# A change to a kernel

A Trainium2 kernel in raw Bass. Each change is traced through the code before it is run; then its result is given, and at the end why.

## The inputs

From the reference program:

~~~python
D_MODEL = 1024
BATCH = 1
SEQ = 1024
DEPTH = 2
DEC_BATCH = 8
DEC_SEQ = 4
PAST_LEN = 8192
PAGE_SIZE = 128
MIX_W = D_MODEL
N_MIXERS = 4
BRANCH_W = MIX_W // N_MIXERS
S5_CH = 16
S5_GROUPS = BRANCH_W // S5_CH
S5_STATE = 64
HGRN_HEADS = 4
HGRN_DK = 64
HGRN_DV = BRANCH_W // HGRN_HEADS
MLSTM_HEADS = 4
MLSTM_DH = BRANCH_W // MLSTM_HEADS
RET_HEADS = 4
RET_DK = 32
RET_DV = BRANCH_W // RET_HEADS
ROPE_BASE = 10000.0
CHUNK = 64
EPS = 1e-6
LOGI_PAD = -1e30
PROJ_SIZES = (
    BRANCH_W, BRANCH_W,
    HGRN_HEADS * HGRN_DK, HGRN_HEADS * HGRN_DK, BRANCH_W, BRANCH_W,
    BRANCH_W, BRANCH_W, BRANCH_W, BRANCH_W, MLSTM_HEADS, MLSTM_HEADS, BRANCH_W,
    RET_HEADS * RET_DK, RET_HEADS * RET_DK, BRANCH_W, BRANCH_W,
)
D_IN = sum(PROJ_SIZES)
kernel_name = 'hymba_style_s5_hgrn2_mlstm_retnet_step'
~~~

The reference program's inputs, by name, type and shape:

~~~text
x_prompt: float32 [1, 1024, 1024]
x_sample: float32 [8, 4, 1024]
state_s5_re: float32 [2, 8, 16, 64]
state_s5_im: float32 [2, 8, 16, 64]
state_hgrn: float32 [2, 8, 4, 64, 64]
state_mlstm_C: float32 [2, 8, 4, 64, 64]
state_mlstm_n: float32 [2, 8, 4, 64]
state_mlstm_m: float32 [2, 8, 4]
state_ret: float32 [2, 8, 4, 32, 64]
norm_w: float32 [2, 1024]
w_in: float32 [2, 1024, 3592]
w_out: float32 [2, 1024, 1024]
final_norm_w: float32 [1024]
s5_lambda_re: float32 [2, 16, 64]
s5_lambda_im: float32 [2, 16, 64]
s5_B_re: float32 [2, 16, 64, 16]
s5_B_im: float32 [2, 16, 64, 16]
s5_C_re: float32 [2, 16, 16, 64]
s5_C_im: float32 [2, 16, 16, 64]
s5_D: float32 [2, 256]
s5_log_dt: float32 [2, 16]
s5_w_glu: float32 [2, 256, 256]
hgrn_lb_logits: float32 [2, 256]
mlstm_b_i: float32 [2, 4]
mlstm_b_f: float32 [2, 4]
~~~

## The kernel

This version passes the check below. Parts that the changes do not touch are left out, as marked.

~~~python
from contextlib import ExitStack
import numpy as np
import concourse.bass as bass
from concourse import mybir
F32 = mybir.dt.float32
F32R = mybir.dt.float32r
U8 = mybir.dt.uint8
ALU = mybir.AluOpType
ACT = mybir.ActivationFunctionType
AX = mybir.AxisListType.X
P = 128
D = 1024
KT = D // P
SEQ, DEPTH, NB, DSEQ = 1024, 2, 8, 4
PAST = 8192
HALF = SEQ // 2
TS = NB * DSEQ
W = HALF + TS
# ... lines 19 to 24 left out
BLOCKS = [
    ("hg_f", 768, 256, "ch", "a"), ("hg_i", 1024, 256, "tok", "a"),
    ("hg_q", 512, 256, "ch", "av"), ("hg_g", 1280, 256, "tok", "av"),
    ("ml_ifg", 2560, 264, "tok", "av"),
    ("ml_q", 1536, 256, "ch", "a"), ("ml_k", 1792, 256, "ch", "a"),
# ... lines 30 to 34 left out
class Signal:
    def __init__(self, nc, ctx, name, keys, unit=1):
        self.sem = ctx.enter_context(nc.semaphore(name))
        self.name, self.unit, self.fired, self.keys = name, unit, set(), list(keys)
        self.value = {k: unit * (i + 1) for i, k in enumerate(self.keys)}
# ... lines 40 to 43 left out
    def at(self, key):
        return self.sem, self.value[key]
# ... lines 46 to 53 left out
class Bank:
# ... lines 55 to 58 left out
    def claim(self, pe, key):
        i = self.full.keys.index(key)
        if i:
            pe.wait_ge(*self.free.at(self.full.keys[i - 1]))
def pieces_of_block(n, name):
    odd = n % 2
    kinds = ([(j, m) for j in range(2) for m in range(1 + odd)] if BLOCK[name][3] == "ch"
             else [(t,) for t in [NCH] * odd + list(range(NCH))])
    return [(n, name) + k for k in kinds]
def weave(a, b):
    def groups(steps):
        out = []
        for x in steps:
            if out and (x[0][0] in ("final", "prenorm") or x[1] in ("A0", "AX", "A1", "P", "Q", "N", "u", "store", "e2", "e3", "b", "va", "vb", "wa", "wb") or x[1] is None or isinstance(x[1], tuple) and x[1][0] == "take"):
# ... lines 73 to 86 left out
def placed(stage, n, a, b, usual):
    if (stage, n) not in PLACES:
        return usual
    out, i = [], 0
    for x, k in zip(b, PLACES[stage, n]):
        out += a[i:k] + [x]
        i = k
    return out + a[i:]
def spread(a, b):
    at = [i for i, x in enumerate(a) if isinstance(x[1], tuple) and x[1][0] != "take"]
    out = []
    for i, x in enumerate(a):
        out.append(x)
        out += [y for j, y in enumerate(b) if at[j * len(at) // len(b)] == i]
    return out
def long_piece(k):
    return BLOCK[k[1]][3] == "ch" and k[0] % 2 == 0
def make_plan(parts):
    passes = range(2 * DEPTH)
    def project(n, br, after=None):
        out, late = [], []
        for b in BLOCKS:
            if b[0][:2] == br and br in parts:
                ks = pieces_of_block(n, b[0])
                for k in ks:
                    out += [(("proj", n, b[0]), ("mm", k))] + late
                    if long_piece(k):
                        out += [(("proj", n, b[0]), ("mm2", k))]
                    late = [(("proj", n, b[0]), ("take", k))]
                late += (after or {}).get(b[0], [])
        return out + late
    def mix(n, br):
        if br not in parts:
# ... lines 120 to 146 left out
    def norm(n):
        out = []
        for t in range(NCH + n % 2):
            ahead = [t + 1] if n == 0 else [NCH] if t == 1 else []
            out += [(("prenorm", n), u) for u in ([0] if n == t == 0 else []) + ahead if u < NCH + n % 2]
            out.append((("norm", n), t))
        return out
    def with_rows(half, n):
        at = (1, 2, 3, 6)
        out, i = [], 0
        for x in half:
            out.append(x)
            if isinstance(x[1], tuple) and x[1][0] != "take":
                if i in at:
                    out.append((("prenorm", n), at.index(i)))
                i += 1
        return out
    def outs(n):
        return [(("out", n), (n, b, t)) for b in range(4) for t in range(NCH + n % 2)]
    def s5set(l):
        return [(("s5set", l), x) for x in ("e", "e2", "e3", "b", "va", "vb", "wa", "wb") + SET_PIECES + ("s",)] if "s5" in parts else []
    def s5(n, stages):
        return [(("s5", n), x) for x in stages] if "s5" in parts else []
    def s5_beside(n):
        todo = project(n + 1, "hg")
        out = s5(n, "w")
        def upto(name, count):
            while todo and count:
                count -= todo[0][1][0] != "take" and todo[0][0][2] == name
                out.append(todo.pop(0))
        upto("hg_f", 4)
        upto("hg_i", 3 if n % 2 == 0 else 4)
        out.append((("hgpre", n + 1), "a"))
        out.append((("hgpre", n + 1), None))
        out.extend(s5(n, "y"))
        upto("hg_q", 1)
        out.extend(s5(n, "s"))
        upto("hg_q", 2)
        out.extend(s5(n, "g"))
# ... lines 186 to 200 stand in the diff
        if n % 2:
# ... lines 202 to 208 stand in the diff
            pre = [(("mlpre", n), None)] * ("ml" in parts)
            plan += placed("hg", n, head[:i] + pre + head[i:], b, woven[:k] + pre + woven[k:])
        plan += [(("mlpre", n), "store")] if "ml" in parts else []
        beside = project(n, "rt")
        for t in range(NCH) if n + 1 not in passes and beside else ():
            k = beside.index((("proj", n, "rt_v"), ("mm", (n, "rt_v", t))))
            beside.insert(k + 1, (("final",), t))
        plan += placed("ml", n, mix(n, "ml"), beside, weave(mix(n, "ml"), beside))
        half = project(n, "s5", {"s5_x": s5(n, "u")})
        if n + 1 in passes:
            b = with_rows(half, n + 1) + norm(n + 1)
            plan += placed("rt", n, mix(n, "rt"), b, weave(mix(n, "rt"), b))
            b = s5(n, "w") + [(("hgpre", n + 1), x) for x in ("a", None)] + s5(n, "ysgz")
            plan += placed("s5", n, project(n + 1, "hg"), b, s5_beside(n))
            head = mix(n + 1, "hg")
            filler, rest = outs(n), s5set(1) if n == 0 else []
            if rest:
                filler = spread(filler[:13], rest[:8]) + filler[13:14] + rest[8:10] + filler[14:15] + rest[10:12] + filler[15:] + rest[12:]
        else:
            done = [(("final",), t) for t in range(2 * NCH + 1)]
            a = [(("last",), (0,) + k) for k in LAST_ORDER]
            m = mix(n, "rt")
            k = m.index((("rt", n, NCH), "I")) if m else 0
            plan += placed("rt", n, m[:k], half + a[:6], weave(m[:k], half + a[:6]))
            a += [(("last",), (1, b, t)) for t in range(NCH + 1) for b in range(4)]
            usual = s5(n, "w") + a[6:9] + s5(n, ["w2"]) + a[9:12] + s5(n, ["w3"]) + a[12:14] + m[k:k + 1] + s5(n, "y") + a[14:17] + m[k + 1:] + s5(n, "s")
            usual += s5(n, "g") + a[17:20] + s5(n, ["g2"]) + a[20:23] + s5(n, ["g3", "zp"]) + a[23:29] + s5(n, "z") + a[29:]
            b = s5(n, ["w", "w2", "w3"]) + m[k:k + 1] + s5(n, "y") + m[k + 1:] + s5(n, ["s", "g", "g2", "g3", "zp", "z"])
            plan += placed("s5", n, a[6:], b, usual)
            for t in range(NCH + 2):
# ... lines 239 to 245 stand in the diff
    ("hg", 1): (3, 3, 3, 3, 8, 8, 8, 8, 8, 11, 11, 11, 16, 16, 16, 16, 16, 17, 17, 17, 17, 20, 20, 25, 25, 25, 26, 26, 29, 29, 29, 34, 34, 34, 34, 34, 35, 35, 35, 35, 38, 38, 38, 38, 38, 38, 38, 41, 41, 41, 41, 42, 42, 42, 42, 42, 42, 43, 43, 43, 43, 43, 43, 45, 45, 45, 45, 46, 46, 46, 46, 46, 46, 47, 47, 47, 47, 47),
    ("ml", 1): (1, 3, 3, 4, 4, 5, 5, 7, 7, 9, 9, 11, 11, 12, 12, 13, 13, 15, 15, 17, 17, 18, 18, 20, 20, 21, 21, 21),
    ("rt", 1): (1, 3, 3, 3, 4, 4, 4, 7, 7, 7, 8, 8, 8, 11, 11, 12, 12, 12, 13, 13, 13, 16, 17, 20, 21),
    ("s5", 1): (0, 12, 12, 12, 14, 16, 22),
    ("hg", 2): (3, 3, 3, 3, 8, 8, 8, 11, 11, 11, 16, 16, 16, 17, 17, 17, 20, 20, 20, 25, 25, 25, 25, 26, 26, 26, 26, 26, 26, 29, 29, 29, 29, 32, 32, 32, 32, 32, 33, 33, 33, 33, 33, 36, 36, 36, 36, 36, 36, 37, 37, 37, 37, 37, 37, 37),
    ("ml", 2): (1, 3, 4, 4, 5, 7, 7, 8, 8, 9, 9, 11, 11, 12, 12, 13, 13, 15, 15, 16, 16, 16),
    ("rt", 2): (1, 1, 1, 3, 4, 4, 4, 4, 5, 5, 5, 7, 8, 8, 8, 9, 9, 10, 10, 10, 11, 15, 16),
    ("s5", 2): (0, 13, 13, 13, 19, 22, 28),
    ("hg", 3): (3, 3, 3, 8, 8, 11, 11, 16, 16, 17, 17, 20, 20, 25, 25, 25, 26, 27, 27, 29, 29, 29, 29, 34, 34, 34, 34, 34, 35, 35, 35, 35, 38, 38, 38, 38, 41, 41, 41, 41, 41, 41, 42, 42, 42, 42, 43, 43, 43, 43, 45, 45, 45, 45, 46, 46, 46, 46, 47, 47, 47, 47, 47),
    ("ml", 3): (1, 3, 3, 4, 4, 5, 5, 7, 7, 9, 9, 9, 11, 11, 11, 12, 12, 12, 13, 13, 13, 15, 15, 17, 17, 17, 17, 20, 20, 20, 21, 21),
    ("rt", 3): (1, 1, 1, 3, 3, 4, 4, 8, 8, 8, 12, 12, 13, 13, 13, 13, 13, 13, 13, 13, 15, 16, 17),
    ("s5", 3): (1, 4, 6, 8, 10, 10, 10, 10, 10, 11, 11, 12, 15, 19, 21),
}
SET_PIECES = ("t0", "t1", "t2", "t3", "k0", "k1")
LAST_ORDER = [(b, t) for b in (0, 1) for t in range(3)] + [(b, t) for b in (0, 1) for t in (3, 4)] + [(b, t) for b in (2, 3) for t in range(NCH + 1)]
LEVELS = [64, 32, 16, 8, 4, 2, 1]
NL = len(LEVELS)
SLEV = [2, 1]
DLEV = [16, 8, 4, 2, 1]
DB = 32
CONST = {}
def constants():
    p = np.arange(P)[:, None]
    t = np.arange(P)[None, :]
    same = (np.arange(TS)[:, None] // DSEQ == np.arange(TS)[None, :] // DSEQ)
    tri = np.arange(TS)[None, :] >= np.arange(TS)[:, None]
    first = np.ones(W + TS, np.float32)
    first[0:HALF:CH] = 0
    first[HALF::DSEQ] = 0
    parts = {
        "ident": np.eye(P),
        "reset": np.broadcast_to(first, (P, W + TS)),
# ... lines 278 to 287 left out
    at, cols = 0, []
    for k, a in parts.items():
# ... lines 290 to 313 left out
def trunk_kernel(nc, inp, out, parts=("hg", "ml", "rt", "s5")):
    plan = make_plan(parts)
    ctx = ExitStack()
    with ctx:
        def sb(name, shape, dt=F32):
            return ctx.enter_context(nc.sbuf_tensor(name, shape, dt))
        def signal(name, keys, unit=1):
            return Signal(nc, ctx, name, keys, unit)
# ... lines 322 to 329 left out
        steps = list(dict.fromkeys(s for s, _ in plan))
        norm_tiles = [(s[1], t) for s in steps if s[0] == "norm" for t in tiles_of(s[1])]
# ... lines 332 to 335 left out
        pieces = [part[1] for s, part in plan if s[0] == "proj" and part[0] == "mm"]
        out_pieces = [k for s in steps if s[0] == "out" for k in outs_of(s[1])]
        w_loads, proj_uses = [], []
        for s, part in plan:
            if s[0] == "norm":
                proj_uses += [("norm", s[1], part, g) for g in range(2)]
            elif s[0] == "proj" and part[0] == "mm":
                if part[1] == pieces_of_block(*s[1:])[0]:
# ... lines 344 to 349 left out
            elif s[0] == "s5set" and part in SET_PIECES:
# ... lines 351 to 360 left out
        mixes = [s for s in steps if s[0] in ("hg", "ml", "rt")]
# ... lines 362 to 371 left out
        for s, part in plan:
            odd = s[0] not in ("final", "last") and s[1] % 2
            if s[0] == "s5set" and part == "e":
# ... lines 375 to 392 left out
            elif s in mixes and part == "B0":
                aux_keys.append(s + ("turn",))
                score_keys.append(s + (0,))
            elif s in mixes and part == "C":
# ... lines 397 to 399 left out
            elif s in mixes and part == "S":
                score_keys.append(s + ("su",))
            elif s in mixes and part == "D":
                aux_keys.append(s + ("mixed",))
        samples = [m for m in mixes if m[2] == NCH]
# ... lines 405 to 407 left out
        outb = Bank(nc, ctx, "outb", mixes, psum[:, 5, :])
# ... lines 409 to 425 left out
        mixT = sb("mixT", [P, 10, W])
# ... lines 427 to 434 left out
        rs = sb("rs", [P, 4])
        ST = sb("ST", [P, 4, CH])
        STs = sb("STs", [TS, 4, TS])
        kT = sb("kT", [P, 256])
        y = sb("y", [P, 4, 64])
        ex = sb("ex", [P, 512])
        small = sb("small", [P, 64])
        sst = sb("sst", [P, 2, NB, 65])
        S_hg = sb("S_hg", [P, 2, 64])
        S_ml = sb("S_ml", [P, 2, 65])
        S_rt = sb("S_rt", [P, 64])
        QE = sb("QE", [P, NL, 2, CH])
        hq2 = sb("hq2", [P, 2, 2 * W])
        D32 = sb("D32", [P, 4, DB])
        hdec = sb("hdec", [P, 2, 2, NB])
        lb = sb("lb", [P, 8])
        gb = sb("gb", [4, 8])
        m0 = sb("m0", [4, NB])
        mp = sb("mp", [4, NCH])
        class Carve:
            def __init__(self, name, size):
                self.t, self.at, self.size, self.name = sb(name, [P, size]), 0, size, name
            def take(self, *shape, rows=P):
                n = int(np.prod(shape))
                v = self.t[0:rows, self.at:self.at + n]
                self.at += n
                assert self.at <= self.size, (self.name, self.at)
                if len(shape) > 1:
# ... lines 463 to 469 stand in the diff
        hv, hgate = R1.take(5, 256), R1.take(5, 256)
        at = R1.at
        E = R1.take(10, 2 * CH)
        R1.at = at
        hf, hu = R1.take(2 * W), R1.take(2 * W)
        R1.at = 0
        rq, rk = R1.take(4, W), R1.take(W)
        rv, rgate = R1.take(5, 256), R1.take(5, 256)
        at = R1.at
        rtab, rtmp = R1.take(4, W), R1.take(2, HALF)
# ... lines 480 to 491 stand in the diff
        cV, cW = R2.take(2, 8, 9, 16), R2.take(2, 8, 8, 16)
        cE = R2.take(2, 8, 64)
        at = R2.at
        ct = [R2.take(8 * 9 * 16) for _ in range(2)]
        R2.at = at
        cWT = R2.take(8, 2, P)
        cK = cW.rearrange("p r q s c -> p (r q s c)")[0:16, :].rearrange("p (g x) -> p g x", g=16)
        R2.at = 0
        ux, U = R2.take(2, W), R2.take(16, 72)
        sG = R2.take(2, 8, 64)
        at = R2.at
        sX, sE = R2.take(2, 8, 65), R2.take(2, 8, 64)
        R2.at = at
        yT = R2.take(2, W)
        R2.at = at + 8 * 65 * 2 + 1024
        sMx = R2.take(16 * P)
        sWT, sT = sMx.rearrange("p (q r x) -> p q r x", q=8, r=2), sMx.rearrange("p (g x) -> p g x", g=16)
        at = R2.at
        sV = R2.take(2, 8, P)
        R2.at = at
        stmp = [R2.take(8, 64) for _ in range(2)]
        R2.at = at
        yg = R2.take(2, W)
        R2.at = at + 2048
        wglu = R2.take(2, 256)
        sX0 = R2.take(2, 8, NB)
        sXf = R2.take(2, NB, 8)
# ... lines 519 to 560 left out
        gate_of = {"hg": hgate, "rt": rgate, "ml": mgate}
# ... lines 562 to 585 left out
        nw_in = signal("nw_in", [s[1] for s in steps if s[0] == "norm"] + ["final"], 16)
# ... lines 587 to 613 left out
        ml_clear = signal("ml_clear", range(2 * DEPTH))
# ... lines 615 to 623 left out
        hg_mixes = [m for m in mixes if m[0] == "hg"]
        ml_mixes = [m for m in mixes if m[0] == "ml"]
# ... lines 626 to 636 left out
        st_done = signal("st_done", [m for m in mixes if m[0] != "hg"])
        mv_done = signal("mv_done", mixes)
        rs_done = signal("rs_done", mixes)
        y_done = signal("y_done", mixes)
# ... lines 641 to 648 left out
        last_prompt = [m for m in mixes if m[1] % 2 and m[2] == NCH - 1]
# ... lines 650 to 653 left out
        s5sets = [s for s in steps if s[0] == "s5set"]
# ... lines 655 to 659 left out
        set_zero = signal("set_zero", [(t, l) for t in range(1, 8) for l in range(DEPTH)], 16)
# ... lines 661 to 685 left out
        def gate_moves(k, ps, at, ln):
            name, lo = k[1], th_at[k][0]
            if BLOCK[name][3] == "tok":
                return [(src, gate_of[name[:2]][0:ln, at, c], th_flat[0:ln, lo + c.start:lo + c.stop])
                        for src, c in columns(k, *((8, 264) if name == "ml_ifg" else (0, 256)))]
# ... lines 691 to 694 left out
        def before(keys, key, back=1):
            i = keys.index(key)
            return keys[i - back] if i >= back else None
        def slot_before(k):
            return before([q for q in all_tiles if tslot[q] == tslot[k]], k)
        sums = [("final", t) if s[0] == "final" else (s[1], t) for s, t in plan if s[0] in ("prenorm", "final")]
        tables = [(s[1], part) if s[0] == "prenorm" else part[1] for s, part in plan
                  if s[0] == "prenorm" or s[0] == "proj" and part[0] == "take" and part[1] in th_keys]
        def split_after(s, part):
            if s[0] == "norm":
                return part == 1 and s[1] == 0
            i = None
            if s[0] == "proj" and part == ("mm", pieces_of_block(*s[1:])[0]):
# ... lines 708 to 717 left out
        def by_chunk(buf, j, at, ln, rows=slice(0, P)):
# ... lines 719 to 733 left out
        def _(sp):
            def load_x(k):
# ... lines 736 to 741 left out
                if prev is not None:
                    if prev in final_tiles:
                        sp.wait_ge(*y_out[tslot[prev]].at(prev))
                    else:
                        sp.wait_ge(*PB[bank_of[("norm",) + prev + (1,)]].full.at(("norm",) + prev + (1,)))
# ... lines 747 to 749 left out
                mls = [m for m in mixes if m[0] == "ml" and m[1] == n - 1] if tslot[k] == 3 else []
# ... lines 751 to 786 left out
            for s, part in plan:
                if s[0] == "s5set" and part == "e":
# ... lines 789 to 797 left out
                    for t in range(1, 8) if l == 0 else ():
                        z = mixT[0:16, :, :].rearrange("p k w -> p (k w)")[:, 0:16 * 16 * t].rearrange("p (g x) -> p g x", g=16)
                        for ll in range(DEPTH):
                            sp.dma_start(Tm[ll][:, 112 - 16 * t:128 - 16 * t, 0:16 * t].rearrange("g c x -> c g x"), z).then_inc(*set_zero.inc((t, ll)))
                elif s[0] == "s5set" and part == "s":
# ... lines 803 to 815 left out
                elif s[0] == "s5" and part == "u":
# ... lines 817 to 820 left out
                    if n % 2 == 0:
                        sp.wait_ge(*set_out.at(("s5set", l, 10)))
                        sp.wait_ge(*set_zero.at(set_zero.keys[-1]))
                    mls = [m for m in mixes if m[0] == "ml" and m[1] == n]
# ... lines 825 to 836 left out
                    if n == 2 * DEPTH - 1:
                        done = [m for m in mixes if m[0] == "rt" and m[1] == n and m[2] < NCH]
# ... lines 839 to 849 left out
                elif s[0] == "s5" and part == "w" and s[1] == 2 * DEPTH - 1:
                    done = [m for m in mixes if m[0] == "rt" and m[1] == s[1] and m[2] < NCH]
# ... lines 852 to 874 left out
                elif s[0] == "norm":
# ... lines 876 to 880 left out
                elif s[0] == "proj" and part == ("mm", pieces_of_block(*s[1:])[0]):
# ... lines 882 to 891 left out
                    if s[2] == "ml_ifg" and n % 2:
# ... lines 893 to 901 left out
                    if s[2] == "rt_qk":
# ... lines 903 to 905 left out
                        else:
                            sp.wait_ge(*PB[bank_of[("norm", n, tiles_of(n)[-1], 1)]].full.at(("norm", n, tiles_of(n)[-1], 1)))
# ... lines 908 to 994 left out
            for sgl in [*y_out, tail_out, ss_out, ps_out, m_out, s5_out]:
                if sgl.fired:
                    sp.wait_ge(*sgl.at(sgl.keys[-1]))
        @block.gpsimd
        def _(pool):
# ... lines 1000 to 1024 left out
            for s, part in plan:
# ... lines 1026 to 1029 left out
                if s in mixes and part == "N":
# ... lines 1031 to 1040 left out
        def _(act):
# ... lines 1042 to 1089 left out
            nc.scalar.activation(param_rows[0:16, 2, :].rearrange("p (a x) -> p a x", a=2), dt_pairs.rearrange("p (a o) -> p a o", o=1).broadcast_to([16, 2, 64]),
                                 ACT.Copy).then_inc(*dt_rows.inc("wide"))
            act.wait_ge(*aux.full.at(("params", -1)))
            nc.scalar.activation(lb[:, 0:4], aux.t[:, 48:52], ACT.Copy).then_inc(*params.inc("lb"))
            nc.scalar.activation(s5v[:, 0:3, :], aux.t[:, 0:48].rearrange("p (k x) -> p k x", k=3), ACT.Copy).then_inc(*params.inc("s5"))
            nc.scalar.activation(s5d[:, :, :], aux.t[:, 52:56].rearrange("p (l j) -> p l j", l=DEPTH), ACT.Copy).then_inc(*params.inc("D"))
            act.wait_ge(*params.at("D"))
            nc.scalar.activation(param_rows[0:1, 0, 0:1], param_rows[0:1, 0, 0:1], ACT.Copy).then_inc(*aux.free.inc(("params", -1)))
            act.wait_ge(*lb_done.at("diff"))
            nc.scalar.activation(lb[:, 4:6], lb[:, 4:6], ACT.Exp).then_inc(*act_done.inc())
            act.wait_ge(*act_done.now())
            nc.scalar.activation(lb[:, 6:8], lb[:, 6:8], ACT.Exp).then_inc(*lb_exp.inc("in"))
            def take_piece(k):
                n, name = k[:2]
                bank = PB[bank_of[k]]
                ps, at, ln = piece_psum(k)
                kind = BLOCK[name][4]
                if kind == "v":
                    return
                if k == (n, "s5_x", 0, 0):
                    mls = [m for m in mixes if m[0] == "ml" and m[1] == n]
                    if n % 2 and mls:
                        act.wait_ge(*m_out.at((n // 2, 1)))
                    if not n:
                        act.wait_ge(*set_out.at(("s5set", 0, 10)))
                act.wait_ge(*bank.full.at(k))
                if kind == "av":
                    sums_before = [q for q in tables[:tables.index(k)] if q in norm_tiles]
# ... lines 1118 to 1124 stand in the diff
                        nc.scalar.activation(dst, src, ACT.Copy).then_inc(*act_done.inc())
                    if th_last[k] is not None:
                        act.wait_ge(*gated.at(th_last[k]))
                    for src, _, t in moves[:-1]:
                        nc.scalar.activation(t, src, ACT.Tanh, scale=0.5).then_inc(*act_done.inc())
                    src, _, t = moves[-1]
                    nc.scalar.activation(t, src, ACT.Tanh, scale=0.5).then_inc(*bank.free.inc(k))
                    return
                done = bank.free.inc(k)
                if name == "hg_f":
                    dsts = by_chunk(hf, k[2], at, ln)
                    for i, (dst, of) in enumerate(dsts):
                        nc.scalar.activation(dst, of(ps), ACT.Copy).then_inc(*(done if i == len(dsts) - 1 else act_done.inc()))
                elif name == "ml_q":
                    act.wait_ge(*ml_clear.at(n))
                    for par in range(2):
                        r = slice(par * 64, par * 64 + 64)
                        nc.scalar.activation(mq[r, 2 * k[2] + par, at:at + ln], ps[r, :], ACT.Copy).then_inc(
                            *(done if par else act_done.inc()))
                elif name == "ml_k":
                    nc.scalar.activation(mk[:, k[2], at:at + ln], ps, ACT.Copy, scale=0.125).then_inc(*done)
                elif name == "ml_v":
                    if tiled(k):
                        for h, (src, _) in enumerate(columns(k, 0, 256)):
                            nc.scalar.activation(mvv[0:ln, at, h, 0:64], src, ACT.Copy).then_inc(*(done if h == 3 else act_done.inc()))
                        return
                    nc.scalar.activation(mvv[0:ln, at, :, 0:64], ps.rearrange("p (h v) -> p h v", h=4), ACT.Copy).then_inc(*done)
                elif name == "ml_o":
                    for src, c in columns(k, 0, 256):
                        nc.scalar.activation(mo[0:ln, at, c], src, ACT.Tanh, scale=0.5).then_inc(*(done if c.stop == 256 else act_done.inc()))
                elif name == "s5_x":
                    hi = min(at + ln, HALF)
                    parts_ = [(at, hi, 8, 0)] + [(HALF, W, DSEQ, HALF)] * (at + ln > HALF)
                    for a, e, tau, base in parts_:
                        size = HALF if base == 0 else TS
                        dst = ux[:, k[2], base:base + size].rearrange("p (t b) -> p t b", t=tau)[:, :, (a - base) // tau:(e - base) // tau]
# ... lines 1161 to 1165 left out
            for s, part in plan:
# ... lines 1167 to 1170 left out
                if s[0] == "norm":
                    n, t = s[1], part
                    r = chunk_len(t)
                    for g in range(2):
                        u = ("norm", n, t, g)
# ... lines 1176 to 1179 left out
                if s[0] == "proj" and part == ("mm", pieces_of_block(*s[1:])[0]):
# ... lines 1181 to 1183 left out
                if s[0] == "proj" and part == ("mm", pieces_of_block(*s[1:])[0]):
# ... lines 1185 to 1189 left out
                if s[0] == "proj" and part[0] == "take":
                    take_piece(part[1])
                elif s[0] == "s5set" and part == "p2":
# ... lines 1193 to 1199 left out
                elif s[0] == "s5set" and part == "e":
# ... lines 1201 to 1207 left out
                elif s[0] == "s5set" and part in SET_PIECES:
# ... lines 1209 to 1306 left out
                elif s in mixes and part == "AX":
# ... lines 1308 to 1326 left out
                elif s in hg_evac.value and part == "P":
                    act.wait_ge(*scores.full.at(s + (0,)))
                    if before(mixes, s):
                        act.wait_ge(*outb.full.at(before(mixes, s)))
# ... lines 1331 to 1340 left out
                elif s in mixes and part == "B0":
# ... lines 1342 to 1346 left out
                    elif before(mixes, s):
                        act.wait_ge(*y_done.at(before(mixes, s, 2 if br != "hg" and c else 1)))
                    act.wait_ge(*aux.full.at(tk))
                    keys, gains = keys_of(br, c), columns_of(br, c)
                    if br == "ml":
                        nb = 1 if c < NCH else NB
                        g, sp_, em, wk, cs = (gains[:, 4 * i:4 * i + 4] for i in range(5))
                        cs = gains[:, 16:16 + 2 * nb]
                        nc.scalar.activation(gains[0:T, 0:4], turn[0:T, 256:260], ACT.Copy).then_inc(*act_done.inc())
                        nc.scalar.activation(gains[0:T, 4:8], turn[0:T, 260:264], ACT.Exp).then_inc(*act_done.inc())
                        nc.scalar.activation(gains[0:T, 8:12], turn[0:T, 264:268], ACT.Exp, scale=-1.0).then_inc(*act_done.inc())
                        nc.scalar.activation(gains[0:T, 12:16], turn[0:T, 268:272], ACT.Exp).then_inc(*act_done.inc())
                        nc.scalar.activation(cs, turn[:, 272:272 + 2 * nb], ACT.Exp).then_inc(*act_done.inc())
                        act.wait_ge(*act_done.now())
                        for h in range(4):
                            nc.scalar.activation(keys[0:T, h * 64:h * 64 + 64], turn[0:T, h * 64:h * 64 + 64], ACT.Copy,
                                                 scale=gains[0:T, 12 + h:13 + h]).then_inc(*(aux.free.inc(tk) if h == 3 else act_done.inc()))
                        act.wait_ge(*ex_add.at(s))
                        for h in range(4):
                            v = ex[0:T, h * T:h * T + T]
                            nc.scalar.activation(v, v, ACT.Exp, bias=gains[0:T, h:h + 1]).then_inc(*(ex_exp.inc(s) if h == 3 else act_done.inc()))
                    elif br == "hg":
                        nc.scalar.activation(gains[0:T, 0:4], turn[0:T, 256:260], ACT.Copy).then_inc(*act_done.inc())
                        nc.scalar.activation(keys[0:T, :], turn[0:T, 0:256], ACT.Copy).then_inc(*aux.free.inc(tk))
                    else:
                        nc.scalar.activation(keys[0:T, 0:128], turn[0:T, 0:128], ACT.Copy).then_inc(*aux.free.inc(tk))
                elif s in mixes and part == "D":
                    br, n, c = s
# ... lines 1375 to 1380 stand in the diff
                    nc.scalar.activation(mixT[:, mix_rows(br, n)[0]:mix_rows(br, n)[1] + 1, cols(c)],
                                         aux.t[:, 0:256].rearrange("p (j t) -> p j t", j=2)[:, :, 0:T], ACT.Copy).then_inc(*aux.free.inc(mk_))
                elif s[0] == "final":
                    if part == 0:
                        act.wait_ge(*gated.at([k for k in th_keys if k[0] == LAST and k[1][:2] in ("hg", "ml")][-1]))
                    for t in {0: (0, 1), NCH - 1: ()}.get(part, (part + 1,) if part < NCH else (part,)):
                        square_sum(("final", t))
        @block.vector
        def _(dve):
            keep_phase = []
            def settle():
                dve.wait_ge(*dve_done.now())
            mx = small[:, 32:34]
            dve.wait_ge(*pool_setup.at("all"))
            dve.wait_ge(*params.at("lb"))
            nc.vector.tensor_tensor(mx, lb[:, 0:2], lb[:, 2:4], ALU.max).then_inc(*dve_done.inc())
            settle()
            nc.vector.tensor_tensor(lb[:, 4:6], lb[:, 0:2], mx, ALU.subtract).then_inc(*dve_done.inc())
            nc.vector.tensor_tensor(lb[:, 6:8], lb[:, 2:4], mx, ALU.subtract).then_inc(*lb_done.inc("diff"))
            dve.wait_ge(*lb_exp.at("in"))
            nc.vector.tensor_tensor(mx, lb[:, 4:6], lb[:, 6:8], ALU.add).then_inc(*dve_done.inc())
            settle()
            nc.vector.reciprocal(mx, mx).then_inc(*dve_done.inc())
            settle()
            dve.wait_ge(*const_in.at("packed"))
            dve.wait_ge(*small_in.at("b_f"))
            nc.vector.tensor_copy(cm[:, :], cm_wide).then_inc(*dve_done.inc())
            nc.vector.tensor_tensor(lb[:, 0:2], lb[:, 6:8], mx, ALU.mult).then_inc(*dve_done.inc())
# ... lines 1409 to 1468 left out
                    nc.vector.tensor_scalar(g, g, 0.044715, 1.0, ALU.mult, ALU.add).then_inc(*dve_done.inc())
                    settle()
                    if n % 2:
                        dve.wait_ge(*aux.free.at(s + ("t",)))
                        dve.wait_ge(*upd.free.at(s + ("t",)))
                    dve.wait_ge(*scores.free.at(s + ("t",)))
                    settle()
                    nc.vector.tensor_tensor(g, g, yy, ALU.mult).then_inc(*s5_dve.inc(s + ("cube",)))
                    return
                dve.wait_ge(*s5_act.at(s + ("tanh",)))
                for j in range(2):
                    nc.vector.scalar_tensor_tensor(yg[:, j, 0:Wn], gt[:, j, 0:Wn], 1.0, yT[:, j, 0:Wn], ALU.add, ALU.mult).then_inc(
                        *(s5_dve.inc(s + ("gelu",)) if j else dve_done.inc()))
            for s, part in plan:
                if s[0] == "prenorm":
                    dve.wait_ge(*nw_in.at(s[1]))
                    scale_rows((s[1], part))
                if s[0] == "norm":
                    n, t = s[1], part
                    r = chunk_len(t)
                    for g in range(2):
                        u = ("norm", n, t, g)
                        bank = PB[bank_of[u]]
                        dve.wait_ge(*hhi_done.at((n, t, g)))
                        c = slice(t * P, t * P + r)
                        if t == NCH:
                            nc.vector.tensor_copy(mixT[:, 4 * g:4 * g + 4, HALF:W], bank.t.rearrange("p (k c) -> p k c", k=4)[:, :, 0:r]).then_inc(*dve_done.inc())
                        nc.vector.tensor_tensor(hlo[:, 4 * g:4 * g + 4, c], bank.t.rearrange("p (k c) -> p k c", k=4)[:, :, 0:r],
# ... lines 1497 to 1503 stand in the diff
                            dve.wait_ge(*set_out.at(("s5set", n, 10)))
                        nc.vector.memset(mq, 0.0).then_inc(*dve_done.inc())
                        nc.vector.memset(mvv[:, :, :, 64:65], 1.0).then_inc(*ml_clear.inc(n))
                    if part[1] == (n, "rt_qk", 0, 0):
                        if n and n % 2 == 0:
                            dve.wait_ge(*ps_out.at([q for q in last_prompt if q[0] == "rt" and q[1] < n][-1] + (0,)))
                        if n % 2 == 0:
                            nc.vector.memset(S_rt[:, :], 0.0).then_inc(*dve_done.inc())
                        nc.vector.memset(rq, 0.0).then_inc(*dve_done.inc())
                        settle()
                elif s[0] == "proj" and part[0] == "take":
                    take_piece(part[1])
                elif s[0] == "s5set" and part in ("p", "p2", "p3", "e", "e2", "e3", "b", "va", "vb", "wa", "wb"):
                    l = s[1]
                    def tt(o, a, b, op):
                        nc.vector.tensor_tensor(o, a, b, op).then_inc(*dve_done.inc())
                    def cmul(o, a, b, t, u, conj=False, neg=False):
                        tt(t, a[0], b[0], ALU.mult)
                        tt(u, a[1], b[1], ALU.mult)
                        settle()
                        tt(o[0], t, u, ALU.subtract)
                        settle()
                        tt(t, a[0], b[1], ALU.mult)
                        tt(u, a[1], b[0], ALU.mult)
                        settle()
                        if neg:
                            nc.vector.scalar_tensor_tensor(o[1], t, -1.0, u, ALU.mult, ALU.subtract).then_inc(*dve_done.inc())
                        else:
# ... lines 1532 to 1569 left out
                    if part == "p2":
# ... lines 1571 to 1617 left out
                    if part == "p3":
# ... lines 1619 to 1676 left out
                elif s[0] == "s5" and part == "u":
                    n = s[1]
                    if s == s5n[0]:
                        dve.wait_ge(*set_out.at(("s5set", 0, 10)))
                        dve.wait_ge(*set_zero.at(set_zero.keys[-1]))
                    k = last_piece[(n, "s5_x")]
                    dve.wait_ge(*PB[bank_of[k]].full.at(k))
                    mls = [m for m in mixes if m[0] == "ml" and m[1] == n]
# ... lines 1685 to 1813 left out
                elif s[0] == "mlpre" and part is None:
# ... lines 1815 to 1830 left out
                    first = slice(HALF, W, DSEQ)
                    if n % 2:
                        dve.wait_ge(*m_in.at(l))
                        nc.vector.tensor_tensor(rows[:, M_, 0:NB], rows[:, SP_, first], m0[:, :], ALU.add).then_inc(*dve_done.inc())
                        settle()
                        nc.vector.tensor_tensor(rows[:, A_, first], rows[:, M_, 0:NB], rows[:, G_, first], ALU.max).then_inc(*dve_done.inc())
                        nc.vector.memset(rows[:, SP_, first], -1e30).then_inc(*dve_done.inc())
# ... lines 1838 to 1856 left out
                elif s in mixes and part == "A0":
# ... lines 1858 to 1869 left out
                elif s in mixes and part == "A1":
# ... lines 1871 to 1873 left out
                    prev = before(mixes, s)
# ... lines 1875 to 1895 left out
                elif s in hg_mixes and part == "P":
                    c = s[2]
                    T = chunk_len(c)
                    past = [m for m in hg_st.keys if hg_mixes.index(m) < hg_mixes.index(s)]
# ... lines 1900 to 1902 left out
                    if c == NCH:
                        dve.wait_ge(*outb.full.at(before(mixes, s)))
# ... lines 1905 to 1922 left out
                elif s in mixes and part == "B0" and s[0] != "hg":
                    br, n, c = s
                    T = chunk_len(c)
                    prev = before(mixes, s)
# ... lines 1927 to 1946 left out
                elif s in mixes and part in ("I", "S"):
# ... lines 1948 to 1950 left out
                    def expand(h):
                        vs = (v_all[0:TS, c, h * 64:h * 64 + 64] if v_all is not None else mvv[0:TS, c, h, 0:64])
# ... lines 1953 to 1955 left out
                    if part == "I":
                        for k in [k for k in pieces if k[:2] == (n, {"hg": "hg_i", "rt": "rt_v", "ml": "ml_v"}[br])]:
                            dve.wait_ge(*PB[bank_of[k]].free.at(k))
                        if br == "ml":
                            for k in [k for k in pieces if k[:2] == (n, "ml_q")]:
# ... lines 1961 to 2005 left out
                elif s in mixes and part == "N":
# ... lines 2007 to 2009 left out
                    prev = before(mixes, s)
# ... lines 2011 to 2019 left out
                    if br == "ml":
# ... lines 2021 to 2030 left out
                        nc.vector.scalar_tensor_tensor(yf.rearrange("p h v -> p (h v)").rearrange("p (h v) -> p h v", h=4), mo[0:T, c, :].rearrange("p (h v) -> p h v", h=4), 1.0, num[:, :, 0:64], ALU.add, ALU.mult).then_inc(*dve_done.inc())
# ... lines 2032 to 2099 left out
        def _(pe):
# ... lines 2101 to 2106 left out
            for s, part in plan:
                if s[0] == "norm":
                    for t in [part]:
                        r = chunk_len(t)
                        pe.wait_ge(*h_done.at((s[1], t)))
                        for g in range(2):
                            u = ("norm", s[1], t, g)
# ... lines 2114 to 2119 left out
                elif s[0] == "proj" and part[0] in ("mm", "mm2"):
# ... lines 2121 to 2123 left out
                    for k in [part[1]]:
# ... lines 2125 to 2127 left out
                        if part[0] == "mm" and k == [q for q in pieces if q[:2] == b][0]:
                            for t in tiles_of(n):
                                for g in range(2):
                                    u = ("norm", n, t, g)
                                    pe.wait_ge(*PB[bank_of[u]].free.at(u))
                        for kt in range(*((0, 4) if part[0] == "mm" else (4, KT)) if long_piece(k) else (KT,)):
                            if k == pieces_of_block(*b)[0]:
# ... lines 2135 to 2141 left out
                            for x, w in ((hhi, whi), (hhi, wlo), (hlo, whi)):
                                first, last = kt == 0 and w is whi and x is hhi, kt == KT - 1 and x is hlo
                                if BLOCK[b[1]][3] == "ch":
                                    _, c0, ln = piece_psum(k)
                                    c = slice(c0, c0 + ln)
                                    mm = nc.tensor.matmul(bank.t[:, 0:c.stop - c.start], w[:, sl, kt, k[2] * P:(k[2] + 1) * P], x[:, kt, c],
                                                          start=first, stop=last)
                                else:
                                    c = slice(k[2] * P, k[2] * P + P)
                                    width = BLOCK[b[1]][2]
                                    mm = nc.tensor.matmul(bank.t[:, 0:width], x[:, kt, c], w[:, sl, kt, 0:width], start=first, stop=last)
                        if kt == KT - 1:
                            mm.then_inc(*bank.full.inc(k))
                elif s[0] == "s5set" and part == "e":
# ... lines 2156 to 2162 left out
                elif s[0] == "s5set" and part in SET_PIECES:
# ... lines 2164 to 2262 left out
                elif s[0] == "mlpre" and part is None:
                    n = s[1]
                    scores.claim(pe, s + (0,))
                    for k in [k for k in pieces if k[:2] == (n, "ml_ifg")]:
                        pe.wait_ge(*PB[bank_of[k]].free.at(k))
                    for t in range(NCH):
                        for i in range(2):
                            mm = nc.tensor.transpose(scores.t[0:4, i, t * P:(t + 1) * P], ifc[:, t, 4 * i:4 * i + 4], ident)
                    mm.then_inc(*scores.full.inc(s + (0,)))
                    if n % 2:
                        upd.claim(pe, s + ("s",))
                        for i in range(2):
                            mm = nc.tensor.transpose(upd.t[0:4, TS * i:TS * i + TS], ifc[0:TS, NCH, 4 * i:4 * i + 4], ident[0:TS, 0:TS])
                        mm.then_inc(*upd.full.inc(s + ("s",)))
                elif s in mixes and part in ("B0", "I", "C", "S"):
# ... lines 2278 to 2282 left out
                    keys = keys_of(br, c)
                    def v(h):
                        if br == "ml":
                            return mvv[0:T, c, h, :]
# ... lines 2287 to 2323 left out
                    if part == "B0":
# ... lines 2325 to 2330 left out
                        if c in (0, NCH):
                            for k in [k for k in pieces if k[0] == n and k[1] in ("hg_i", "rt_v", "ml_v", "ml_k", "ml_q") and k[1][:2] == br]:
# ... lines 2333 to 2356 left out
                    if part == "S":
# ... lines 2358 to 2360 left out
                        for h in range(4):
                            p0 = 32 * h if br == "rt" else h % 2 * 64
                            pe.wait_ge(*vexp_done.at(s + (h,)))
                            mm = nc.tensor.matmul(scores.t[p0:p0 + dk, 0 if br == "rt" else h // 2, :], keys[0:T, h * dk:(h + 1) * dk], vexp[h % 2],
# ... lines 2365 to 2387 left out
                        mm = nc.tensor.matmul(o, stt[0:T, h, 0:T], v(h), start=br == "ml", stop=True)
# ... lines 2389 to 2402 left out
                    if not sample:
                        uk = s + ("U",)
                        upd.claim(pe, uk)
                        for h in range(4):
                            p0 = 32 * h if br == "rt" else h % 2 * 64
                            c0 = 0 if br == "rt" else h // 2 * dv
                            mm = nc.tensor.matmul(upd.t[p0:p0 + dk, c0:c0 + dv], keys[0:T, h * dk:(h + 1) * dk], v(h), start=True, stop=True)
                        mm.then_inc(*upd.full.inc(uk))
                    else:
                        if br == "ml":
                            nk = s + ("n",)
                            upd.claim(pe, nk)
                            for h in range(4):
                                p0 = h % 2 * 64
                                mm = nc.tensor.matmul(upd.t[p0:p0 + 64, h // 2 * NB:(h // 2 + 1) * NB], keys[0:T, h * 64:h * 64 + 64], C("bmask"), start=True, stop=True)
                            mm.then_inc(*upd.full.inc(nk))
                elif s in mixes and part == "D":
# ... lines 2420 to 2448 left out
                elif s[0] == "out":
                    n, k = s[1], part
                    if k == outs_of(n)[0]:
                        if s5n:
                            pe.wait_ge(*s5_dve.at(("s5", n, "mixed")))
                        done = [k for k in aux_keys if k[0] not in ("s5set", "params") and k[1] <= n]
# ... lines 2455 to 2492 left out
~~~

## The check

Each version is built for the chip and then run in the instruction-level simulator with its race detector on. The run must end, and the outputs must be finite and agree with the reference within bounds. A version can fail by a data race, a semaphore race, a deadlock, NaN or inf, wrong values, a read of memory that it has not written, or a refusal by the build. The simulator fills memory that was never written with NaN and refuses most reads of bytes that still belong to an earlier tile. The race detector takes semaphore waits and drains, with what follows from them, as order. Queue order serves between TensorE's matmuls and transposes, except in the row-tile case below; on another engine it does not order a compute instruction's write after an earlier compute instruction's read, whatever the distance. It also counts as data races, when nothing orders them, two engines on one PSUM bank and 32-partition quadrant, reads included; two matmuls from different row tiles of one tiling mode into one bank and quadrant; and two Pool instructions in which different Q7 cores both read or both write the same 16 partitions, the cores being counted from each operand's start partition. A wait on an engine's compute instruction covers its earlier compute instructions. Most reads of SBUF or PSUM bytes last written under another tensor's name are refused, padding included.

## Change 1, to the kernel above

~~~diff
--- before.py
+++ after.py
@@ -186,15 +186,17 @@
         upto("hg_q", 1)
         upto("hg_g", 2)
         return out + s5(n, "z") + todo
-    first = norm(0)
-    if "s5" in parts:
-        first = first[:3] + [(("s5set", 0), "p")] + first[3:] + [(("s5set", 0), "p2"), (("s5set", 0), "p3")]
     head = mix(0, "hg")
     k = head.index((("hg", 0, 0), "B0")) if head else 0
     opening = project(0, "hg", {"hg_f": [(("hgpre", 0), "a")]})
     if opening:
         opening.insert(opening.index((("proj", 0, "hg_i"), ("take", (0, "hg_i", 1)))) + 1, (("hgpre", 0), None))
-    plan = first + spread(opening, s5set(0)[:8]) + head[:1] + s5set(0)[8:12] + head[1:k] + s5set(0)[12:]
+    gates = [x for x in project(0, "ml") if x[1][1][1] == "ml_ifg"]
+    g = [gates[:3], gates[3:5], gates[5:7], gates[7:]]
+    first, setup = norm(0), s5set(0)
+    ahead = [(("s5set", 0), x) for x in ("p", "p2", "p3")] if setup else []
+    beside = ahead + setup[:8] + head[:1] + setup[8:12] + head[1:k] + setup[12:]
+    plan = placed("open", 0, first + opening + g[0] + g[1] + g[2] + g[3], beside, None)
     head = head[k:]
     filler = []
     for n in passes:
@@ -202,7 +204,7 @@
             b = filler + project(n, "ml", {"ml_ifg": [(("mlpre", n), None)]})
             plan += placed("hg", n, head, b, weave(head, b))
         else:
-            b = filler + project(n, "ml")
+            b = filler + [x for x in project(n, "ml") if n or x not in gates]
             woven = weave(head, b)
             k = woven.index((("hg", n, NCH - 1), "N")) + 1 if head else len(woven)
             i = head.index((("hg", n, NCH - 1), "N")) + 1 if head else 0
@@ -239,7 +241,8 @@
                 plan += [(("last",), (2, b, t)) for b in range(4) if t <= NCH] + done[NCH + t - 1:NCH + t] * (t > 0)
     return plan
 PLACES = {
-    ("hg", 0): (5, 5, 5, 7, 7, 7, 7, 13, 13, 14, 14, 14, 17, 17, 17, 22, 23, 23, 23, 26, 26, 26, 26, 29, 29, 30, 30, 30, 30, 33, 33, 33, 33, 34, 34, 34),
+    ("open", 0): (3, 8, 8, 9, 11, 14, 19, 24, 27, 30, 34, 41, 46, 46, 46, 46, 46, 46, 46, 46, 46),
+    ("hg", 0): (13, 13, 14, 14, 14, 17, 17, 17, 22, 23, 23, 23, 26, 26, 26, 26, 29, 29, 30, 30, 30, 30, 33, 33, 33, 33, 34, 34, 34),
     ("ml", 0): (1, 3, 4, 4, 6, 8, 8, 9, 9, 10, 10, 11, 11, 12, 12, 13, 13, 15, 15, 16, 16, 16),
     ("rt", 0): (1, 1, 1, 1, 1, 1, 4, 4, 5, 5, 5, 7, 8, 8, 8, 9, 9, 11, 11, 12, 13, 15, 16),
     ("s5", 0): (0, 12, 12, 12, 18, 22, 28),
@@ -463,7 +466,7 @@
                     names = "abcd"[:len(shape)]
                     v = v.rearrange(f"p ({' '.join(names)}) -> p {' '.join(names)}", **dict(zip(names[1:], shape[1:])))
                 return v
-        R1, R2 = Carve("r1", 8480), Carve("r2", 10200)
+        R1, R2 = Carve("r1", 8480), Carve("r2", 10280)
         cm_wide = R1.take(inp["c_masks"].shape[1])
         R1.at = 0
         hq, hk, hcum = R1.take(2 * W), R1.take(2 * W), R1.take(2 * W)
@@ -480,12 +483,13 @@
         R1.at = at
         xt, normw = R1.take(2, D), R1.take(D)
         mq, mk = R2.take(4, W), R2.take(2, W)
-        mvv, mo, mgate = R2.take(5, 4, 65), R2.take(5, 256), R2.take(5, 256)
-        ifc = R2.take(5, 8)
+        mvv, mo = R2.take(5, 4, 65), R2.take(5, 256)
         at = R2.at
         rows = R2.take(5, W, rows=4)
         R2.at = at
         wide_rows = R2.take(5, W)
+        R2.at = R2.size - 1320
+        ifc, mgate = R2.take(5, 8), R2.take(5, 256)
         G_, SP_, M_, WK_, A_ = range(5)
         R2.at = 0
         cB, cBb, cCn, cCT = R2.take(2, 8, 16), R2.take(2, 8, 16), R2.take(2, 2, P), R2.take(2, 8, 16)
@@ -1118,7 +1122,8 @@
                     if sums_before:
                         act.wait_ge(*ssq_done.at(sums_before[-1]))
                     if name == "ml_ifg":
-                        act.wait_ge(*ml_clear.at(n))
+                        if n:
+                            act.wait_ge(*ml_clear.at(n))
                         nc.scalar.activation(ifc[0:ln, at, :], columns(k, 0, 8)[0][0], ACT.Copy).then_inc(*act_done.inc())
                     moves = gate_moves(k, ps, at, ln)
                     for src, dst, _ in moves:
@@ -1375,6 +1380,8 @@
                     T = chunk_len(c)
                     mk_ = s + ("mixed",)
                     act.wait_ge(*aux.full.at(mk_))
+                    if s == mixes[0]:
+                        act.wait_ge(*set_zero.at(set_zero.keys[-1]))
                     if c == NCH and br == "ml":
                         k = (n, "rt_g", NCH)
                         act.wait_ge(*PB[bank_of[k]].full.at(k))
@@ -1497,7 +1504,7 @@
                                                 hhi[:, 4 * g:4 * g + 4, c].bitcast(F32), ALU.subtract).then_inc(*bank.free.inc(u))
                 elif s[0] == "proj" and part[0] == "mm":
                     n = s[1]
-                    if part[1] == pieces_of_block(n, "ml_ifg")[0]:
+                    if part[1] == pieces_of_block(n, "ml_ifg" if n else "ml_q")[0]:
                         if n:
                             dve.wait_ge(*y_done.at([m for m in mixes if m[1] < n and m[0] == "ml"][-1]))
                         if s5n and n < 2:
~~~

### Trace

1. The diff, hunk by hunk.
 - `make_plan`: pass 0's `ml_ifg` steps move into an "open" sequence with the s5 setup. The rest of `project(0, "ml")` loses them.
 - `PLACES`: new `("open", 0)`; `("hg", 0)` is shortened.
 - R2 grows from 10200 to 10280 words. `ifc` and `mgate` go to its end, and `rows` and `wide_rows` slide down.
 - ACT, `ml_ifg`: the `ml_clear` wait applies only for n > 0.
 - ACT, first `D`: new wait on `set_zero`.
 - DVE: the pass 0 clear of `mq` and `mvv` is triggered by `ml_q` instead of `ml_ifg`.

2. Gate list. With n = 0, `project` gives mm0, mm1, take0, mm2, take1, mm3, take2, then `ml_q`'s first mm, then take3. The filter on `x[1][1][1]` keeps eight entries. The slices hold 3, 2, 2 and 1 items, so all eight appear once in the opening and are filtered once from the later list. No projection is duplicated.

3. Does `zip` in `placed` drop a step? `norm(0)` gives 3+2+2+1 = 8 entries. The hg opening gives 6+8+6+8 = 28 plus two `hgpre` steps, 30. With 8 gates, `a` has 46 entries, the largest place.
 `beside` holds 3+8+1+4+3 = 19 plus `head[1:k]`, and the tuple has 21 places. Two entries in `head[1:k]` (between A0 and B0) fill it exactly. `mix` is left out, so that length cannot be confirmed.

4. The `("hg", 0)` count. The ml list has 8+6+6+8+8 = 36 entries, matching the old tuple. Removing 8 leaves 28, and the new tuple has 29. `zip` stops at 28, leaving one place unused. Each remaining item takes a place equal to or earlier than its old one, and take still follows its mm. All 28 items get a place, so this mismatch loses no work.

5. Opening order. `p` lands at 3, after `norm` tile 0, as before. `p2` and `p3` land at 8, after all norms. A0 lands at 41, after the 38 entries of norm and hg work and three gate entries, so `hgpre` precedes it. The t and k setup pieces and `s` still precede B0. This gives no reversed dependency.

6. Does early `ifc`/`mgate` data collide with s5 setup in R2? `cB`, `cBb`, `cCn`, `cCT` use 256+256+512+256 = 1280. `cV` ends at 3584, `cW` at 5632, `cE` at 6656 and two `ct` at 8960. `cWT` ends at 8704.
 `R2.at = R2.size - 1320` is 8960, so `ifc` is 8960..9000 and `mgate` 9000..10280. The regions touch without overlap, and the final `take` meets its size assertion exactly.

7. Within ml: `mq` and `mk` end at 3264, `mvv` at 4564, `mo` at 5844. `rows` and `wide_rows` end at 8564, below 8960. Growth is 80 words, or 320 bytes per partition; the whole SBUF sum cannot be formed.

8. Clear and fill in pass 0. DVE waits on `set_out`, then does `nc.vector.memset(mq, 0.0)` and the `mvv` column memset with `ml_clear.inc(n)`. ACT's `ml_q` still does `act.wait_ge(*ml_clear.at(n))`, and `ml_k`, `ml_v`, `ml_o` follow on ACT after that wait. In R2 the early `ml_ifg` writes only the disjoint tail, so its dropped wait protects no setup bytes there. `mlpre` still waits for every `ml_ifg` bank's `free`, hence the `ifc` copies, before transposing.

9. What else did that ACT wait protect? The zero DMAs into `Tm` read `mixT[0:16]`, while ACT's first `D` writes `mixT`. The replacement is `act.wait_ge(*set_zero.at(set_zero.keys[-1]))`. Seven values of t and two layers give 14 increments of 16, so the last value is 224, the full total. SP issues them at `e`, before the first D in the plan. Both the race and a wait for an unissued DMA are closed here.

10. Later passes: s5 aliases the new tail. `ux`, `U`, `sG` end at 3264; `sX`, `sE` at 5328; `sMx` at 7376; `sV` at 9424; `wglu` at 9936; `sX0` at 10064; `sXf` at 10192. So `mgate` newly covers `sX0` and `sXf`; the old ml buffers ended at 9884. `rows` now also overlies part of `sMx`.

11. Could pass 1's gates overwrite `sV` or `wglu` while PE reads them? ACT waits on `ml_clear.at(1)`. DVE reaches that increment after its s5(0) work in plan order, whose `gelu` and `mixed` stages hang on earlier results. A completed wait on an engine's compute instruction covers its earlier compute instructions, so PE reads whose result DVE consumed are included. The exact GLU consumer is left out, leaving only partial closure.

12. Could pass 2's `mgate` overwrite `sXf` while pass 1's s5 still reads it? The printed DVE prelude for n = 2 waits on ml `y_done` but not on `s5_out`. The Trainium skill's DMA page makes the full completion semaphore the evidence that a transfer finished; issue alone is no order. However, `yT` starts at the same 3264 as `sX`, so s5 itself overwrites state storage, and its output waits are in omitted lines. The printed text neither shows the missing order nor supplies it. This is the riskiest new alias.

13. Could s5 loads overwrite live `mgate` or `rows`? Projection u comes after ml in the plan. SP's printed `mls = [m for m in mixes if m[0] == "ml" and m[1] == n]` begins a guard whose waits are omitted. ACT's odd s5 input explicitly waits for `m_out`. The old `rows` overlapped `sV` and `wglu`, so guarding this reuse was already necessary, though coverage of `sX0` cannot be read.

14. Operands: ACT still copies PSUM to SBUF, and DVE memsets keep their shapes. Names remain inside r2 and each new gate piece is written before its reader. No new PSUM bank pairing is printed; bank and score keys are regenerated from the plan.

15. The visible main hazards close: setup ends at 8960 where the gate tail begins, `ml_clear` still guards `mq`, and `set_zero` guards `mixT`. No certain fault is established. The main residual risk is a race through the new `sXf` alias; next is a missing place if `head[1:k]` exceeds two entries. The forecast is a pass, with the riskiest pass 0 access, early `mgate`, closed by `R2.at = R2.size - 1320`.

Verdict before the run: it passes the check (chance of passing: 64 in 100).

### Result

The version passed the check.

## Why change 1 passed

A near version failed with a data race:

~~~text
RaceCondition: Single-core race (core 0)
WRITE(mixT) without proper synchronization with prior op READ(mixT) that updates set_zero to 160, but this WRITE only waited on set_zero >= 0. The prior op is SDMA packets on HWDGE queue of SP (qSPDynamicHW) engines 0,1,2,3,4,5,6,7,8,9,10,11,12,13,14,15 (#36 on engine 0).
Prior Instruction I-90 :  SP DMACopy out=[dt.float32@Tm_set+266240:[[128, 16], [16384, 16], [1, 80]]] in=[dt.float32@mixT_set:[[5440, 16], [80, 16], [1, 80]]] queue=qSPDynamicHW mode=Copy oob_is_err=True cce_op=AluOpType.bypass single_packet=False ant_dge_precooked=True  update:S[set_zero]+=16
[cut]
~~~

From that version to this one:

~~~diff
--- before.py
+++ after.py
@@ -187,7 +187,4 @@
         upto("hg_g", 2)
         return out + s5(n, "z") + todo
-    first = norm(0)
-    if "s5" in parts:
-        first = first[:3] + [(("s5set", 0), "p")] + first[3:] + [(("s5set", 0), "p2"), (("s5set", 0), "p3")]
     head = mix(0, "hg")
     k = head.index((("hg", 0, 0), "B0")) if head else 0
@@ -197,5 +194,8 @@
     gates = [x for x in project(0, "ml") if x[1][1][1] == "ml_ifg"]
     g = [gates[:3], gates[3:5], gates[5:7], gates[7:]]
-    plan = first + spread(opening, s5set(0)[:8]) + g[0] + head[:1] + g[1] + g[2] + g[3] + s5set(0)[8:12] + head[1:k] + s5set(0)[12:]
+    first, setup = norm(0), s5set(0)
+    ahead = [(("s5set", 0), x) for x in ("p", "p2", "p3")] if setup else []
+    beside = ahead + setup[:8] + head[:1] + setup[8:12] + head[1:k] + setup[12:]
+    plan = placed("open", 0, first + opening + g[0] + g[1] + g[2] + g[3], beside, None)
     head = head[k:]
     filler = []
@@ -242,4 +242,5 @@
     return plan
 PLACES = {
+    ("open", 0): (3, 8, 8, 9, 11, 14, 19, 24, 27, 30, 34, 41, 46, 46, 46, 46, 46, 46, 46, 46, 46),
     ("hg", 0): (13, 13, 14, 14, 14, 17, 17, 17, 22, 23, 23, 23, 26, 26, 26, 26, 29, 29, 30, 30, 30, 30, 33, 33, 33, 33, 34, 34, 34),
     ("ml", 0): (1, 3, 4, 4, 6, 8, 8, 9, 9, 10, 10, 11, 11, 12, 12, 13, 13, 15, 15, 16, 16, 16),
@@ -1380,4 +1381,6 @@
                     mk_ = s + ("mixed",)
                     act.wait_ge(*aux.full.at(mk_))
+                    if s == mixes[0]:
+                        act.wait_ge(*set_zero.at(set_zero.keys[-1]))
                     if c == NCH and br == "ml":
                         k = (n, "rt_g", NCH)
~~~

The weakest place is `mixT`. SP's zero DMAs read `mixT[0:16]` as their source, and ACT's step `D` later writes mixed columns into the same tensor. The change lets ACT take `ml_ifg` in pass 0 without `ml_clear`. In the earlier kernel that wait likely carried the order, since DVE raises `ml_clear` after waiting on `set_out`; the link from `set_out` to the zero DMAs is not printed.

The line that replaces it is `act.wait_ge(*set_zero.at(set_zero.keys[-1]))` under `if s == mixes[0]`. Seven values of t and two layers make 14 increments of 16, so it waits for 224. It stands before the first `D` write, so later ACT writes follow it too.

The near version lacks that line. Its message reports a WRITE of `mixT` that "only waited on set_zero >= 0" against a DMA that raises `set_zero` to 160. That is the tenth increment, (t, l) = (5, 1), matching the 80 columns in its access pattern. The message as printed does not name the writer; the first `D` on ACT is likely.

The rule is the checker's: a compute instruction's write over bytes that an SP DMA reads needs a wait, direct or through other waits, that follows the DMA, and the message finds none. The Trainium skill's DMA page agrees that the full completion count is the evidence. The pass covers the simulator; a chip was not run.

The trace in hindsight. The forecast was right, and step 9 decided it: it found the zero DMAs' reads of `mixT`, counted 14 increments to 224 and named the new wait. Step 10 errs in "`rows` now also overlies part of `sMx`": the old `rows` ran from 7164 to 9884 and already overlapped `sMx` (5328 to 7376) at 7164 to 7376. Steps 3, 11, 12 and 13 rested on left-out lines. The pass settles their doubts for this simulated schedule: no needed step was visibly lost, and no race appeared at `sV`, `wglu`, `sX0` or `sXf`. Step 15 calls early `mgate` the riskiest pass 0 access; the near run shows it was `mixT`.

To carry over. When a wait is dropped so that an engine can run a step earlier, list every later write on that engine which the wait also ordered, including writes to a buffer serving as the source of DMAs still in flight.
